# A change to a kernel

A Trainium2 kernel in Tile. Each change is traced through the code before it is run; then its result is given, and at the end why.

## The inputs

From the reference program:

~~~python
D_MODEL = 1024
BATCH = 1
SEQ = 2048
DEPTH = 1
LRU_WIDTH = D_MODEL
LRU_BLOCKS = 16
LRU_BLOCK_W = LRU_WIDTH // LRU_BLOCKS
CONV_WIDTH = 4
LRU_C = 8.0
HEAD_DIM = 64
N_Q_HEADS = 16
N_KV_HEADS = 2
GQA_GROUP = N_Q_HEADS // N_KV_HEADS
ATTN_WIDTH = N_Q_HEADS * HEAD_DIM
KV_WIDTH = N_KV_HEADS * HEAD_DIM
WINDOW = 128
BLOCK = 128
IN_WIDTH = 2 * LRU_WIDTH + ATTN_WIDTH + 2 * KV_WIDTH
MIX_WIDTH = LRU_WIDTH + ATTN_WIDTH
D_FF = 4 * D_MODEL
EPS = 1e-6
NEG_INF = -1e30
kernel_name = "hymba_rglru_swa_sink_hybrid"
_drawn_inputs = setup_inputs
def setup_inputs(seed: int = 0) -> dict:
    key = jax.random.key(seed)
    ks = jax.random.split(key, 24)
    f32 = jnp.float32
    def nrm(k, shape, scale):
        return jax.random.normal(k, shape, f32) * scale
    def gain(k, n):
        return jnp.ones((DEPTH, n), f32) + 0.02 * jax.random.normal(k, (DEPTH, n), f32)
    x = jax.random.normal(ks[0], (BATCH, SEQ, D_MODEL), f32)
    base = jax.random.uniform(ks[9], (DEPTH, LRU_WIDTH), f32, minval=0.9, maxval=0.999)
    s = base ** (1.0 / LRU_C)
    lru_lambda = jnp.log(s) - jnp.log1p(-s)
    return {
        "x": x,
        "norm_mix_g": gain(ks[1], D_MODEL),
        "w_in": nrm(ks[2], (DEPTH, D_MODEL, IN_WIDTH), D_MODEL ** -0.5),
        "conv_w": nrm(ks[3], (DEPTH, CONV_WIDTH, LRU_WIDTH), CONV_WIDTH ** -0.5),
        "conv_b": nrm(ks[4], (DEPTH, LRU_WIDTH), 0.02),
        "w_gate_a": nrm(ks[5], (DEPTH, LRU_BLOCKS, LRU_BLOCK_W, LRU_BLOCK_W), LRU_BLOCK_W ** -0.5),
        "b_gate_a": nrm(ks[6], (DEPTH, LRU_WIDTH), 0.02),
        "w_gate_x": nrm(ks[7], (DEPTH, LRU_BLOCKS, LRU_BLOCK_W, LRU_BLOCK_W), LRU_BLOCK_W ** -0.5),
        "b_gate_x": nrm(ks[8], (DEPTH, LRU_WIDTH), 0.02),
        "lru_lambda": lru_lambda,
        "attn_sinks": nrm(ks[10], (DEPTH, N_Q_HEADS), 0.5),
        "lru_out_g": gain(ks[11], LRU_WIDTH),
        "attn_out_g": gain(ks[12], ATTN_WIDTH),
        "w_out": nrm(ks[13], (DEPTH, MIX_WIDTH, D_MODEL), MIX_WIDTH ** -0.5),
        "norm_mlp_g": gain(ks[14], D_MODEL),
        "w_mlp_up": nrm(ks[15], (DEPTH, D_MODEL, D_FF), D_MODEL ** -0.5),
        "w_mlp_down": nrm(ks[16], (DEPTH, D_FF, D_MODEL), D_FF ** -0.5),
        "norm_final_g": jnp.ones((D_MODEL,), f32) + 0.02 * jax.random.normal(ks[17], (D_MODEL,), f32),
    }
def setup_inputs(seed=0):
    import zlib
    import numpy as np
    out = dict(_drawn_inputs(seed))
    spreads = {}
    factors = {'b_gate_a': 8.0,
     'b_gate_x': 8.0,
     'attn_sinks': 8.0,
     'lru_out_g': 5.394,
     'attn_out_g': 5.409,
     'norm_mlp_g': 3.805,
     'norm_final_g': 2.88}
    for name, (base, spread) in spreads.items():
        noise = np.random.default_rng([zlib.crc32(name.encode()), seed]).standard_normal(out[name].shape)
        drawn = base * np.exp(spread * noise) if base else spread * noise
        out[name] = __import__('jax').numpy.asarray(drawn.astype(out[name].dtype))
    for name, factor in factors.items():
        out[name] = (out[name] * factor).astype(out[name].dtype)
    return out
~~~

## The kernel

This version passes the check below.

~~~python
from contextlib import ExitStack
import concourse.bass as bass
import concourse.tile as tile
from concourse import mybir
from concourse.masks import make_identity
from concourse._compat import with_exitstack
F32 = mybir.dt.float32
F32R = mybir.dt.float32r
F16 = mybir.dt.float16
BF16 = mybir.dt.bfloat16
AF = mybir.ActivationFunctionType
ALU = mybir.AluOpType
AX = mybir.AxisListType
PSUM = bass.MemoryType.PSUM
P = 128
SEQ = 2048
D = 1024
KT = D // P
T = 1024
NCH = SEQ // T
NT = T // P
HALF = 512
NF = 4 * D // P
HD = 64
WIN = 128
EPS = 1e-6
NEG = -1e30
PSCALE = 32768.0
V_CW, V_CB, V_BA, V_BX, V_LAM, V_LG, V_AG = 0, 4, 5, 6, 7, 8, 9
@with_exitstack
def hybrid_block_kernel(
    ctx: ExitStack,
    tc: tile.TileContext,
    x: bass.AP,
    w_in: bass.AP,
    w_out: bass.AP,
    w_up: bass.AP,
    w_down: bass.AP,
    w_gate: bass.AP,
    vecs: bass.AP,
    sinks: bass.AP,
    g_mix: bass.AP,
    g_mlp: bass.AP,
    g_fin: bass.AP,
    out: bass.AP,
):
    nc = tc.nc
    act = nc.scalar
    dve = nc.vector
    pe = nc.tensor
    def f32(ap):
        return ap.bitcast(F32)
    const = ctx.enter_context(tc.tile_pool(name="const", bufs=1))
    hpool = ctx.enter_context(tc.tile_pool(name="hpool", bufs=4))
    wr = ctx.enter_context(tc.tile_pool(name="wr", bufs=4))
    ws = ctx.enter_context(tc.tile_pool(name="ws", bufs=5))
    gpool = ctx.enter_context(tc.tile_pool(name="gpool", bufs=1))
    small = ctx.enter_context(tc.tile_pool(name="small", bufs=4))
    upool = ctx.enter_context(tc.tile_pool(name="upool", bufs=1))
    mmp = ctx.enter_context(tc.tile_pool(name="mmp", bufs=1, space=PSUM))
    hbp = ctx.enter_context(tc.tile_pool(name="hbp", bufs=1, space=PSUM))
    def U(i, name, dt=F32, shape=(P, D)):
        return upool.tile(list(shape), dt, name=name, tag=f"u{i}")
    def bank(i, name, shape=(P, HALF)):
        if i < 2:
            return hbp.tile(list(shape), F32, name=name, tag="b01", bufs=2)
        return hbp.tile(list(shape), F32, name=name, tag=f"b{i}")
    def pair(i, name):
        return [bank(2 * i, name), bank(2 * i + 1, name)]
    mm_next = [0]
    def mm(name, i=None):
        if i is None:
            i = mm_next[0]
            mm_next[0] ^= 1
        return mmp.tile([P, D], F32, name=name, tag=f"mm{i}")
    def mm_halves(name):
        ps = mm(name)
        return [ps[:, :HALF], ps[:, HALF:]]
    X1_SLOT = (0, 1, 2, 6, 5, 7, 3, 4)
    ident = const.tile([P, P], F32, name="ident")
    make_identity(nc, ident)
    vec = const.tile([P, 10, KT], F32, name="vec")
    snk = const.tile([P, 16], F32, name="snk")
    epst = const.tile([P, 1], F32, name="epst")
    nc.gpsimd.memset(epst, EPS)
    warm = const.tile([P, 1], F32, name="warm")
    act.activation(warm, epst, AF.Sqrt)
    masks = []
    for i in range(2):
        mk = const.tile([P, 2 * P], F32, name=f"mask{i}")
        nc.gpsimd.memset(mk, 0.0 if i == 0 else NEG)
        if i == 0:
            nc.gpsimd.affine_select(out=mk[:, :P], in_=mk[:, :P], compare_op=ALU.is_gt,
                                    fill=NEG, base=0, pattern=[[1, P]], channel_multiplier=-1)
        else:
            nc.gpsimd.memset(mk[:, P:], 0.0)
        nc.gpsimd.affine_select(out=mk[:, P:], in_=mk[:, P:], compare_op=ALU.is_ge,
                                fill=NEG, base=0, pattern=[[-1, P]], channel_multiplier=1)
        masks.append(mk)
    kcar = const.tile([P, 2, 2, 2 * P], F32R, name="kcar")
    vcar = const.tile([P, 3, P], BF16, name="vcar")
    halo = const.tile([P, KT, 3], F32, name="halo")
    hcar = const.tile([P, KT], F32, name="hcar")
    dve.memset(f32(kcar), 0.0)
    for t_ in (vcar, halo, hcar):
        dve.memset(t_, 0.0)
    gd = const.tile([P, 2, 2, P], F32R, name="gd")
    dve.memset(f32(gd), 0.0)
    def split_weight(src, slots=None):
        raw = wr.tile([P, D], F32, name="wraw", tag="wr")
        nc.sync.dma_start(raw, src)
        if slots is None:
            hi, lo = [ws.tile([P, D], F32R, name=n_, tag="ws") for n_ in ("whi", "wlo")]
        else:
            hi, lo = U(slots[0], "whi", F32R), U(slots[1], "wlo", F32R)
        act.activation(hi, raw, AF.Copy)
        dve.tensor_tensor(lo, raw, f32(hi), op=ALU.subtract)
        return hi, lo
    def rstd_of(ss, n, nm):
        r = small.tile([P, n], F32, name="rs_" + nm, tag="rs_" + nm)
        act.activation(r, ss, AF.Sqrt, scale=1.0 / D, bias=epst)
        dve.reciprocal(r, r)
        return r
    def sumsq(src, nm):
        ss = small.tile([P, 1], F32, name="ss_" + nm, tag="ss_" + nm)
        junk = small.tile([P, D], BF16, name="junk", tag="junk", bufs=1)
        act.activation(junk, src, AF.Square, accum_out=ss)
        return ss
    def new_h():
        return [[hpool.tile([P, KT, HALF], F32R, name="ht", tag="ht") for _ in range(2)]
                for _ in range(2)]
    def norm_a(src, xn, g, nm):
        r = rstd_of(sumsq(src, nm), 1, nm)
        dve.scalar_tensor_tensor(out=xn, in0=src, scalar=r, in1=g, op0=ALU.mult, op1=ALU.mult)
    def norm_b(xn, ht, t, ps=None):
        ps = ps or mm_halves("tps")
        n, tt = divmod(t, NT // 2)
        for m in range(2):
            o = ps[m].rearrange("p (k n) -> p k n", k=KT // 2)
            for k in range(KT // 2):
                kk = m * KT // 2 + k
                pe.transpose(o[:, k, :], xn[:, kk * P:(kk + 1) * P], ident)
            hi = ht[n][0][:, m * KT // 2:(m + 1) * KT // 2, tt * P:(tt + 1) * P]
            lo = ht[n][1][:, m * KT // 2:(m + 1) * KT // 2, tt * P:(tt + 1) * P]
            act.activation(hi, o, AF.Copy)
            dve.tensor_tensor(lo, o, f32(hi), op=ALU.subtract)
    def proj_mm(ps, w, ht, ns, ks=range(KT)):
        for k in ks:
            for m in ns:
                pe.matmul(ps[m], w[0][:, k * P:(k + 1) * P], ht[m][0][:, k, :], start=(k == 0), stop=False)
                pe.matmul(ps[m], w[0][:, k * P:(k + 1) * P], ht[m][1][:, k, :], start=False, stop=False)
            for m in ns:
                pe.matmul(ps[m], w[1][:, k * P:(k + 1) * P], ht[m][0][:, k, :], start=False,
                          stop=(k == KT - 1))
    def proj_T(src, ht, i=None):
        w = split_weight(src)
        ps = mm("pps", i)
        proj_mm((ps[:, :HALF], ps[:, HALF:]), w, ht, (0, 1))
        return ps
    def proj_T2(srcs, ht, w=None, ps=None):
        w = w or [split_weight(s) for s in srcs]
        ps = ps or [mm_halves("pps") for _ in w]
        for n in range(2):
            for i in range(2):
                proj_mm(ps[i], w[i], ht, (n,))
        return ps
    def load_g(src):
        g = gpool.tile([P, D], F32, name="g", tag="g")
        nc.sync.dma_start(g, src)
        return g
    def stage1(c):
        ht = new_h()
        xs = {}
        def load(t, g):
            xt = U(8 + t, "xt") if c == 0 else wr.tile([P, D], F32, name="xt", tag="wr")
            r0 = c * T + t * P
            nc.sync.dma_start(xt, x[r0:r0 + P, :])
            if g is None:
                g = load_g(g_mix)
            norm_a(xt, xt, g, "mix")
            xs[t] = xt
            return g
        def steps():
            g = None
            for t in range(2):
                g = load(t, g)
            for t in range(NT):
                if t + 2 < NT:
                    load(t + 2, g)
                norm_b(xs.pop(t), ht, t)
                yield
        return ht, steps()
    hn, steps = stage1(0)
    for t, _ in enumerate(steps):
        if t == 2:
            wkv = [split_weight(w_in[KT * 3 + i]) for i in range(2)]
            nc.sync.dma_start(vec, vecs)
            nc.sync.dma_start(snk, sinks)
    for c in range(NCH):
        ssat = const.tile([P, KT, NT], F32, name=f"ssat{c}", tag="ssat")
        ydr = [tc.dram_tile([P, T], F32, name=f"ydr{c}_{j}") for j in range(KT)]
        kps = mm("kps", 1)
        vps = pair(0, "vps")
        if c > 0:
            wkv = [split_weight(w_in[KT * 3 + i]) for i in range(2)]
        proj_T2(None, hn, wkv, ((kps[:, :HALF], kps[:, HALF:]), vps))
        vt = U(8, "vt")
        for m in range(2):
            act.activation(vt[:, m * HALF:(m + 1) * HALF], vps[m], AF.Copy)
        kd = [[U((0, 1, 2, 6)[2 * kv + p_], "kd", F32R) for p_ in range(2)] for kv in range(2)]
        for kv in range(2):
            khi, klo = kd[kv]
            s_ = slice(kv * HD, kv * HD + HD)
            o_ = slice((1 - kv) * HD, (1 - kv) * HD + HD)
            act.activation(khi[s_, :], kps[s_, :], AF.Copy)
            act.activation(khi[o_, :], kps[s_, :], AF.Copy)
            dve.tensor_tensor(klo[s_, :], kps[s_, :], f32(khi[s_, :]), op=ALU.subtract)
            dve.tensor_tensor(klo[o_, :], kps[s_, :], f32(khi[s_, :]), op=ALU.subtract)
            for p_ in range(2):
                act.activation(kcar[:, kv, p_, P:], f32(kd[kv][p_][:, :P]), AF.Copy)
        def keys(kv, p_, b):
            return kcar[:, kv, p_, :] if b == 0 else kd[kv][p_][:, (b - 1) * P:(b + 1) * P]
        vpt = (U(5, "vpa", BF16, (P, 5, 3, P)), U(7, "vpb", BF16, (P, 4, 3, P)))
        def vblk(b):
            return vpt[0][:, b] if b < 5 else vpt[1][:, b - 5]
        act.activation(vblk(0), vcar, AF.Copy)
        for hf in range(2):
            tp = bank(2, "vtp", (P, 4, P))
            for b in range(4):
                pe.transpose(tp[:, b, :], vt[:, (hf * 4 + b) * P:(hf * 4 + b + 1) * P], ident)
            vd = vpt[0][:, 1:5] if hf == 0 else vpt[1]
            act.activation(vd[:, :, 0, :], tp, AF.Copy)
            vr = U(3 + hf, "vr", F32, (P, 4, P))
            dve.tensor_tensor(vr, tp, vd[:, :, 0, :], op=ALU.subtract)
            dve.tensor_copy(vd[:, :, 1, :], vr)
            dve.tensor_tensor(vd[:, :, 2, :], vr, vd[:, :, 1, :], op=ALU.subtract)
        if c + 1 < NCH:
            act.activation(vcar, vblk(NT), AF.Copy)
        def new_q(j):
            w = split_weight(w_in[16 + j])
            ps = mm("qps", j % 2)
            def piece(i):
                n, k = divmod(i, 4)
                proj_mm((ps[:, :HALF], ps[:, HALF:]), w, hn, (n,), (2 * k, 2 * k + 1))
            def done():
                qs = [U((16, 8, 9, 10)[(2 * j + hh) % 4], "qs", F32R) for hh in range(2)]
                for hh in range(2):
                    s_ = slice(hh * HD, hh * HD + HD)
                    o_ = slice((1 - hh) * HD, (1 - hh) * HD + HD)
                    act.activation(qs[hh][s_, :], ps[s_, :], AF.Copy, scale=0.125)
                    dve.scalar_tensor_tensor(out=qs[hh][o_, :], in0=ps[s_, :], scalar=0.125,
                                             in1=f32(qs[hh][s_, :]), op0=ALU.mult, op1=ALU.subtract)
                return qs
            return piece, done
        class Head:
            def __init__(self, h, q, yq):
                self.h, self.q, self.yq = h, q, yq
                self.kv = h // 8
                hh = h % 2
                self.st = [U(11 + 2 * hh + i, "st", F32, (P, 4, 2 * P)) for i in range(2)]
                self.mx = small.tile([P, NT], F32, name="mx")
                self.ls = small.tile([P, NT], F32, name="ls")
            def p_of(self, b):
                return self.st[b // 4][:, b % 4, :]
            def scores(self, p):
                sc = bank(0, "sc", (P, 2, 2 * P))
                for i in range(2):
                    b = 2 * p + i
                    for pt in range(2):
                        pe.matmul(sc[:, i, :], self.q[:, b * P:(b + 1) * P],
                                  keys(self.kv, pt, b), start=(pt == 0), stop=(pt == 1))
                for i in range(2):
                    b = 2 * p + i
                    mk = masks[1] if (c == 0 and b == 0) else masks[0]
                    dve.tensor_tensor_reduce(out=self.p_of(b), in0=sc[:, i, :], in1=mk, scale=1.0,
                                             scalar=snk[:, self.h:self.h + 1], op0=ALU.add, op1=ALU.max,
                                             accum_out=self.mx[:, b:b + 1])
                m2 = self.mx[:, 2 * p:2 * p + 2]
                dve.tensor_scalar(m2, m2, -1.0, None, op0=ALU.mult)
                for i in range(2):
                    b = 2 * p + i
                    act.activation(self.p_of(b), self.p_of(b), AF.Exp, bias=self.mx[:, b:b + 1],
                                   accum_out=self.ls[:, b:b + 1])
            def sums(self):
                es = small.tile([P, NT], F32, name="es")
                act.activation(es, self.mx, AF.Exp, bias=snk[:, self.h:self.h + 1])
                dve.tensor_tensor(self.ls, self.ls, es, op=ALU.add)
                dve.tensor_scalar(self.ls, self.ls, PSCALE, None, op0=ALU.mult)
                dve.reciprocal(self.ls, self.ls)
            def values(self, p):
                if p == 0:
                    self.av = bank(3, "av", (P, NT, HD))
                tp = bank(2, "tp", (P, 4, P))
                for i in range(2):
                    for k in range(2):
                        pe.transpose(tp[:, 2 * i + k, :], self.p_of(2 * p + i)[:, k * P:(k + 1) * P], ident)
                pf = U(20 + p % 2, "pf", F16, (P, 2, 4, P))
                phi, plo = pf[:, 0], pf[:, 1]
                act.activation(phi, tp, AF.Copy, scale=PSCALE)
                dve.scalar_tensor_tensor(out=plo, in0=tp, scalar=PSCALE, in1=phi,
                                         op0=ALU.mult, op1=ALU.subtract)
                for i in range(2):
                    b = 2 * p + i
                    nmm = 0
                    for k in range(2):
                        for (pp_, parts) in ((plo, (0, 1)), (phi, (0, 1, 2))):
                            for v_ in parts:
                                pe.matmul(self.av[:, b, :], pp_[:, 2 * i + k, :],
                                          vblk(b + k)[:, v_, self.kv * HD:(self.kv + 1) * HD],
                                          start=(nmm == 0), stop=(nmm == 9))
                                nmm += 1
                if p == 3:
                    rb = self.ls.unsqueeze(2).to_broadcast([P, NT, HD])
                    hh = self.h % 2
                    dve.tensor_tensor(self.yq[:, :, hh * HD:(hh + 1) * HD], self.av, rb, op=ALU.mult)
        def flip(j, yq):
            yt = U(15, "yt")
            for hf in range(2):
                tp = bank(2, "ytp", (P, 4, P))
                for b in range(4):
                    junk = small.tile([P, P], BF16, name="junkq", tag="junkq", bufs=1)
                    act.activation(junk, yq[:, hf * 4 + b, :], AF.Square,
                                   accum_out=ssat[:, j, hf * 4 + b:hf * 4 + b + 1])
                    pe.transpose(tp[:, b, :], yq[:, hf * 4 + b, :], ident)
                act.activation(yt[:, hf * HALF:(hf + 1) * HALF], tp, AF.Copy)
            nc.gpsimd.dma_start(ydr[j], yt)
        NH = 2 * KT
        qs, yqs, heads = {}, {}, {}
        piece, done = new_q(0)
        for i in range(8):
            piece(i)
        qs[0] = done()
        piece, done = new_q(1)
        for i in range(4):
            piece(i)
        for s in range(NH + 1):
            j = s // 2
            if s < NH:
                if s % 2 == 0:
                    yqs[j] = U(3 + j % 2, "yq", F32, (P, NT, P))
                heads[s] = Head(s, qs[j][s % 2], yqs[j])
            if s % 2 == 1 and (s + 3) // 2 < KT:
                piece, done = new_q((s + 3) // 2)
            for p in range(4):
                if s < NH:
                    heads[s].scores(p)
                    if p == 3:
                        heads[s].sums()
                if s > 0:
                    heads[s - 1].values(p)
                    if p == 1 and s % 2 == 1 and s > 1:
                        flip(j - 1, yqs[j - 1])
                if (s + (3 if s % 2 else 2)) // 2 < KT:
                    piece(p if s % 2 else 4 + p)
                    if s % 2 == 0 and p == 3:
                        qs[(s + 2) // 2] = done()
        flip(KT - 1, yqs[KT - 1])
        ss8 = small.tile([P, NT], F32, name="ss8")
        dve.tensor_reduce(ss8, ssat.rearrange("p j t -> p t j"), axis=AX.X, op=ALU.add)
        r_at = rstd_of(ss8, NT, "at")
        if c + 1 < NCH:
            for kv in range(2):
                for p_ in range(2):
                    act.activation(kcar[:, kv, p_, :P], f32(kd[kv][p_][:, T - P:]), AF.Copy)
        if c == 0:
            cpos = const.tile([P, KT], F32, name="cpos")
            cneg = const.tile([P, KT], F32, name="cneg")
            c2 = const.tile([P, KT], F32, name="c2")
            lam = vec[:, V_LAM, :]
            def ctile(nm):
                return small.tile([P, KT], F32, name=nm, tag="c_" + nm, bufs=1)
            sneg = ctile("sneg")
            dve.tensor_scalar(sneg, lam, -1.0, None, op0=ALU.mult)
            aab = ctile("aab")
            dve.tensor_tensor(aab, lam, sneg, op=ALU.min)
            zz = ctile("zz")
            act.activation(zz, aab, AF.Exp)
            ww = ctile("ww")
            dve.tensor_scalar(ww, zz, 2.0, None, op0=ALU.add)
            dve.reciprocal(ww, ww)
            dve.tensor_tensor(ww, ww, zz, op=ALU.mult)
            w2 = ctile("w2")
            dve.tensor_tensor(w2, ww, ww, op=ALU.mult)
            ac = ctile("ac")
            dve.tensor_scalar(ac, w2, 1.0 / 17, 1.0 / 15, op0=ALU.mult, op1=ALU.add)
            for n in (13, 11, 9, 7, 5, 3, 1):
                dve.tensor_tensor(ac, ac, w2, op=ALU.mult)
                dve.tensor_scalar(ac, ac, 1.0 / n, None, op0=ALU.add)
            dve.tensor_tensor(ac, ac, ww, op=ALU.mult)
            dve.tensor_scalar(sneg, sneg, 0.0, 8.0, op0=ALU.max, op1=ALU.mult)
            dve.scalar_tensor_tensor(out=cpos, in0=ac, scalar=16.0, in1=sneg, op0=ALU.mult, op1=ALU.add)
            dve.tensor_scalar(cneg, cpos, -1.0, None, op0=ALU.mult)
            dve.tensor_scalar(c2, cpos, -2.0, None, op0=ALU.mult)
        yls = [None] * KT
        accq = U(4, "accq")
        def split_at(ys, i):
            y = U(16 + i % 2, "yre")
            nc.sync.dma_start(y, ydr[i])
            split_y(ys, i, y, V_AG)
        def split_wo(i):
            return split_weight(w_out[(i + KT) % (2 * KT)], ((16, 17) if i == 12 else None, None, (18, 21), (20, 19))[i % 4])
        def lru_a(j, xps):
            def vcol(i):
                return vec[:, i, j:j + 1]
            wgr = small.tile([P, 2, HD], F32, name="wgr", tag="wgr", bufs=2)
            nc.sync.dma_start(wgr, w_gate[j])
            for s in range(2):
                s_ = slice(s * HD, s * HD + HD)
                act.activation(gd[s_, 0, :, s_], wgr[s_], AF.Copy)
                dve.tensor_tensor(gd[s_, 1, :, s_], wgr[s_], f32(gd[s_, 0, :, s_]), op=ALU.subtract)
            xc = U((16, 20)[j % 2], "xc")
            act.activation(xc, xps, AF.Identity, scale=vcol(V_CW + 3), bias=vcol(V_CB))
            for d in (1, 2, 3):
                w = vcol(V_CW + 3 - d)
                dve.scalar_tensor_tensor(out=xc[:, d:], in0=xps[:, :T - d], scalar=w, in1=xc[:, d:],
                                         op0=ALU.mult, op1=ALU.add)
                dve.scalar_tensor_tensor(out=xc[:, :d], in0=halo[:, j, 3 - d:], scalar=w, in1=xc[:, :d],
                                         op0=ALU.mult, op1=ALU.add)
            dve.tensor_copy(halo[:, j, :], xps[:, T - 3:])
            xhi = U((17, 21)[j % 2], "xhi", F32R)
            xlo = U(18, "xlo", F32R)
            act.activation(xhi, xc, AF.Copy)
            dve.tensor_tensor(xlo, xc, f32(xhi), op=ALU.subtract)
            return [xc, xhi, xlo]
        def lru_b(j, parts):
            xc, xhi, xlo, ge = parts
            odd = j % 2
            def vcol(i):
                return vec[:, i, j:j + 1]
            r_ = U((0, 5)[odd], "r")
            i_ = U((1, 6)[odd], "i")
            for g, gt in ((0, r_), (1, i_)):
                for m, o in enumerate(pair(1, "gps")):
                    hs = slice(m * HALF, (m + 1) * HALF)
                    pe.matmul(o, gd[:, 0, g, :], xhi[:, hs], start=True, stop=False)
                    pe.matmul(o, gd[:, 0, g, :], xlo[:, hs], start=False, stop=False)
                    pe.matmul(o, gd[:, 1, g, :], xhi[:, hs], start=False, stop=True)
                    act.activation(gt[:, hs], o, AF.Sigmoid, bias=vcol(V_BA + g))
            th = U((2, 7)[odd], "th")
            act.activation(th, r_, AF.Tanh, scale=cpos[:, j:j + 1])
            a_ = U(3, "a")
            act.activation(a_, r_, AF.Exp, scale=cneg[:, j:j + 1])
            act.activation(r_, r_, AF.Exp, scale=c2[:, j:j + 1])
            dve.scalar_tensor_tensor(out=th, in0=r_, scalar=1.0, in1=th, op0=ALU.add, op1=ALU.mult)
            act.activation(th, th, AF.Sqrt)
            dve.tensor_tensor(i_, i_, xc, op=ALU.mult)
            dve.tensor_tensor(i_, i_, th, op=ALU.mult)
            dve.tensor_tensor_scan(out=r_, data0=a_, data1=i_, initial=hcar[:, j:j + 1],
                                   op0=ALU.mult, op1=ALU.add)
            dve.tensor_copy(hcar[:, j:j + 1], r_[:, T - 1:T])
            yls[j] = U(8 + j, "yl")
            dve.tensor_tensor(yls[j], r_, ge, op=ALU.mult)
            if j == 0:
                act.activation(accq, yls[j], AF.Square)
            else:
                act.activation(th, yls[j], AF.Square)
                dve.tensor_tensor(accq, accq, th, op=ALU.add)
        def split_y(ys, j, y, gi):
            gcol = vec[:, gi, j:j + 1]
            for n in range(2):
                ysl = y[:, n * HALF:(n + 1) * HALF]
                act.activation(ys[n][0][:, j, :], ysl, AF.Copy, scale=gcol)
                dve.scalar_tensor_tensor(out=ys[n][1][:, j, :], in0=ysl, scalar=gcol,
                                         in1=f32(ys[n][0][:, j, :]), op0=ALU.mult, op1=ALU.subtract)
        def gate(j):
            w = split_weight(w_in[8 + j])
            ps = pair(0, "gpps")
            if j < KT - 1:
                proj_mm(ps, w, hn, (0, 1))
            else:
                for n in range(2):
                    proj_mm(ps, w, hn, (n,))
            ge = U(15 if j % 2 and j < KT - 1 else 19, "ge")
            for m in range(2):
                act.activation(ge[:, m * HALF:(m + 1) * HALF], ps[m], AF.Gelu_apprx_tanh)
            return ge
        parts = lru_a(0, proj_T(w_in[0], hn, 0))
        parts.append(gate(0))
        for j in range(KT):
            if j == KT - 1:
                ys = new_h()
                wo = []
                for i in range(3):
                    split_at(ys, i)
                    wo.append(split_wo(i))
            lru_b(j, parts)
            if j + 1 < KT:
                parts = lru_a(j + 1, proj_T(w_in[j + 1], hn, j % 2))
                parts.append(gate(j + 1))
        ss8 = small.tile([P, NT], F32, name="ss8l")
        for hf in range(2):
            tp = bank(2 + hf, "sqt", (P, 4, P))
            for b in range(4):
                pe.transpose(tp[:, b, :], accq[:, (hf * 4 + b) * P:(hf * 4 + b + 1) * P], ident)
            dve.tensor_reduce(ss8[:, hf * 4:hf * 4 + 4], tp, axis=AX.X, op=ALU.add)
        r_lr = rstd_of(ss8, NT, "lr")
        x1 = []
        for t in range(NT):
            xt = U(X1_SLOT[t], "x1")
            r0 = c * T + t * P
            nc.gpsimd.dma_start(xt, x[r0:r0 + P, :])
            x1.append(xt)
        hm = None
        for grp in range(2):
            if grp == 1:
                ys = new_h()
                for j in range(KT):
                    split_y(ys, j, yls[j], V_LG)
            rr = r_lr if grp else r_at
            for k0, kn in (((0, 3), (3, 3), (6, 2)), ((0, 4), (4, 4)))[grp]:
                wk = wo or [split_wo(grp * KT + k0 + k) for k in range(kn)]
                wo = None
                last = grp == 1 and k0 == 4
                if last:
                    wu = []
                    g2 = load_g(g_mlp)
                for t in range(NT):
                    n, tt = divmod(t, NT // 2)
                    if last:
                        ps = pair(t % 2, "ops")
                    else:
                        ps = mm_halves("ops") if t % 3 else pair(0, "ops")
                    for k in range(kn):
                        yh = ys[n][0][:, k0 + k, tt * P:(tt + 1) * P]
                        ylo = ys[n][1][:, k0 + k, tt * P:(tt + 1) * P]
                        for (a_, b_) in ((yh, 0), (yh, 1), (ylo, 0)):
                            for m in range(2):
                                hs = slice(m * HALF, (m + 1) * HALF)
                                pe.matmul(ps[m], a_, wk[k][b_][:, hs],
                                          start=(k == 0 and a_ is yh and b_ == 0),
                                          stop=(k == kn - 1 and a_ is ylo))
                    for m in range(2):
                        xs_ = x1[t][:, m * HALF:(m + 1) * HALF]
                        dve.scalar_tensor_tensor(out=xs_, in0=ps[m], scalar=rr[:, t:t + 1], in1=xs_,
                                                 op0=ALU.mult, op1=ALU.add)
                    if grp == 0 and k0 == 0 and t < KT - 3:
                        split_at(ys, 3 + t)
                    if last and t in (3, 6):
                        wu.append(split_weight(w_up[len(wu)]))
                    if last:
                        if hm is None:
                            hm = new_h()
                        xn = wr.tile([P, D], F32, name="xn", tag="wr")
                        norm_a(x1[t], xn, g2, "mlp")
                        norm_b(xn, hm, t, pair(t % 2, "tps") if t >= 6 else None)
        def relu2(f, ps):
            s = U(20 + f % 2, "s")
            if isinstance(ps, list):
                for m in range(2):
                    act.activation(s[:, m * HALF:(m + 1) * HALF], ps[m], AF.Relu)
            else:
                act.activation(s, ps, AF.Relu)
            act.activation(s, s, AF.Square)
            hi = U(8 + 2 * (f % 4), "fhi", F32R)
            lo = U(9 + 2 * (f % 4), "flo", F32R)
            dve.tensor_copy(hi, s)
            dve.tensor_tensor(lo, s, f32(hi), op=ALU.subtract)
            return hi, lo
        def up2(f):
            if f == 0 or f + 2 == NF:
                return [relu2(f + i, ps) for i, ps in enumerate(proj_T2((w_up[f], w_up[f + 1]), hm, wu if f == 0 else None))]
            return [relu2(f + i, proj_T(w_up[f + i], hm)) for i in range(2)]
        def down(f0, ffs, steps, fin):
            wk = [split_weight(w_down[f0 + k], (16 + 2 * k, 17 + 2 * k)) for k in range(2)]
            if fin:
                g3 = load_g(g_fin)
            for t in range(NT):
                if steps is not None:
                    next(steps)
                ps = pair(t % 2, "dps")
                for k in range(2):
                    for (a, b_) in ((0, 0), (0, 1), (1, 0)):
                        a_ = ffs[k][a][:, t * P:(t + 1) * P]
                        for m in range(2):
                            hs = slice(m * HALF, (m + 1) * HALF)
                            pe.matmul(ps[m], a_, wk[k][b_][:, hs],
                                      start=(k == 0 and a == 0 and b_ == 0), stop=(k == 1 and a == 1))
                for m in range(2):
                    xs_ = x1[t][:, m * HALF:(m + 1) * HALF]
                    dve.tensor_tensor(xs_, ps[m], xs_, op=ALU.add)
                if fin:
                    r = rstd_of(sumsq(x1[t], "fin"), 1, "fin")
                    dve.scalar_tensor_tensor(out=x1[t], in0=x1[t], scalar=r, in1=g3,
                                             op0=ALU.mult, op1=ALU.mult)
                    r0 = c * T + t * P
                    (nc.sync if c + 1 == NCH else nc.gpsimd).dma_start(out[r0:r0 + P, :], x1[t])
        steps = None
        prev = up2(0)
        for f0 in range(0, NF, 2):
            cur = prev
            if f0 + 2 < NF:
                prev = up2(f0 + 2)
            if f0 + 4 == NF and c + 1 < NCH:
                hn, steps = stage1(c + 1)
            down(f0, cur, steps, f0 + 2 == NF)
            steps = None
def _layout(inputs):
    import numpy as np
    def f(n):
        return np.asarray(inputs[n])
    def cols(w, n):
        return w.reshape(KT, P, n, P).transpose(2, 1, 0, 3).reshape(n, P, D)
    def ch(v):
        return v.reshape(KT, P).T
    def bc(v):
        return np.broadcast_to(v.reshape(1, -1), (P, v.size))
    cw = f("conv_w")[0]
    vecs = np.stack(
        [ch(cw[k]) for k in range(4)]
        + [ch(f(n)[0]) for n in ("conv_b", "b_gate_a", "b_gate_x", "lru_lambda", "lru_out_g", "attn_out_g")],
        axis=1,
    )
    wg = np.stack([f("w_gate_a")[0].reshape(KT, P, HD), f("w_gate_x")[0].reshape(KT, P, HD)], axis=2)
    return [
        ("x", f("x")[0]),
        ("w_in", cols(f("w_in")[0], 26)),
        ("w_out", f("w_out")[0].reshape(16, P, D)),
        ("w_up", cols(f("w_mlp_up")[0], NF)),
        ("w_down", f("w_mlp_down")[0].reshape(NF, P, D)),
        ("w_gate", wg),
        ("vecs", vecs),
        ("sinks", bc(f("attn_sinks")[0])),
        ("g_mix", bc(f("norm_mix_g")[0])),
        ("g_mlp", bc(f("norm_mlp_g")[0])),
        ("g_fin", bc(f("norm_final_g"))),
    ]
def kernel(**inputs):
    import numpy as _np
    import concourse.bacc as _bacc
    import concourse.tile as _tile
    from concourse import mybir as _mybir
    from concourse.bass_utils import run_bass_kernel_spmd as _run
    nc = _bacc.Bacc("TRN2", target_bir_lowering=False, num_devices=1)
    arrays, args = {}, []
    for name, a in _layout(inputs):
        a = _np.ascontiguousarray(a)
        arrays[f"in_{name}_dram"] = a
        args.append(nc.dram_tensor(f"in_{name}_dram", a.shape, _mybir.dt.from_np(a.dtype), kind="ExternalInput").ap())
    args.append(nc.dram_tensor("out_0_dram", (SEQ, D), _mybir.dt.float32, kind="ExternalOutput").ap())
    with _tile.TileContext(nc) as tc:
        hybrid_block_kernel(tc, *args)
    r = _run(nc, [arrays], core_ids=[0])
    return r.results[0]["out_0_dram"].reshape(1, SEQ, D)
~~~

## The check

Each version is built for the chip and then run in the instruction-level simulator with its race detector on. The run must end, and the outputs must be finite and agree with the reference within bounds. A version can fail by a data race, a semaphore race, a deadlock, NaN or inf, wrong values, a read of memory that it has not written, or a refusal by the build. The simulator fills memory that was never written with NaN and refuses most reads of bytes that still belong to an earlier tile. Tile gives a tile its slot at its first write; tiles of one tag take their slots in the order in which the code first writes them, while other ready work may be reordered; a deadlock over slots is found when the kernel is built.

## Change 1, to the kernel above

~~~diff
--- before.py
+++ after.py
@@ -47,7 +47,15 @@
     nc = tc.nc
     act = nc.scalar
     dve = nc.vector
-    pe = nc.tensor
+    class TensorE:
+        pinned = False
+        def matmul(self, *args, **kw):
+            return self.issue(nc.tensor.matmul(*args, **kw))
+        def transpose(self, *args, **kw):
+            return self.issue(nc.tensor.transpose(*args, **kw))
+        def issue(self, ins):
+            return tc.keep_in_program_order(ins) if self.pinned else ins
+    pe = TensorE()
     def f32(ap):
         return ap.bitcast(F32)
     const = ctx.enter_context(tc.tile_pool(name="const", bufs=1))
@@ -287,18 +295,20 @@
                 dve.tensor_tensor(self.ls, self.ls, es, op=ALU.add)
                 dve.tensor_scalar(self.ls, self.ls, PSCALE, None, op0=ALU.mult)
                 dve.reciprocal(self.ls, self.ls)
-            def values(self, p):
+            def probs(self, p):
                 if p == 0:
                     self.av = bank(3, "av", (P, NT, HD))
                 tp = bank(2, "tp", (P, 4, P))
                 for i in range(2):
                     for k in range(2):
                         pe.transpose(tp[:, 2 * i + k, :], self.p_of(2 * p + i)[:, k * P:(k + 1) * P], ident)
-                pf = U(20 + p % 2, "pf", F16, (P, 2, 4, P))
-                phi, plo = pf[:, 0], pf[:, 1]
+                self.pf = U(20 + p % 2, "pf", F16, (P, 2, 4, P))
+                phi, plo = self.pf[:, 0], self.pf[:, 1]
                 act.activation(phi, tp, AF.Copy, scale=PSCALE)
                 dve.scalar_tensor_tensor(out=plo, in0=tp, scalar=PSCALE, in1=phi,
                                          op0=ALU.mult, op1=ALU.subtract)
+            def values(self, p):
+                phi, plo = self.pf[:, 0], self.pf[:, 1]
                 for i in range(2):
                     b = 2 * p + i
                     nmm = 0
@@ -324,6 +334,59 @@
                     pe.transpose(tp[:, b, :], yq[:, hf * 4 + b, :], ident)
                 act.activation(yt[:, hf * HALF:(hf + 1) * HALF], tp, AF.Copy)
             nc.gpsimd.dma_start(ydr[j], yt)
+        def lru_a(j, xps):
+            def vcol(i):
+                return vec[:, i, j:j + 1]
+            wgr = small.tile([P, 2, HD], F32, name="wgr", tag="wgr", bufs=2)
+            nc.sync.dma_start(wgr, w_gate[j])
+            for s in range(2):
+                s_ = slice(s * HD, s * HD + HD)
+                act.activation(gd[s_, 0, :, s_], wgr[s_], AF.Copy)
+                dve.tensor_tensor(gd[s_, 1, :, s_], wgr[s_], f32(gd[s_, 0, :, s_]), op=ALU.subtract)
+            xc = U((16, 20)[j % 2], "xc")
+            act.activation(xc, xps, AF.Identity, scale=vcol(V_CW + 3), bias=vcol(V_CB))
+            for d in (1, 2, 3):
+                w = vcol(V_CW + 3 - d)
+                dve.scalar_tensor_tensor(out=xc[:, d:], in0=xps[:, :T - d], scalar=w, in1=xc[:, d:],
+                                         op0=ALU.mult, op1=ALU.add)
+                dve.scalar_tensor_tensor(out=xc[:, :d], in0=halo[:, j, 3 - d:], scalar=w, in1=xc[:, :d],
+                                         op0=ALU.mult, op1=ALU.add)
+            dve.tensor_copy(halo[:, j, :], xps[:, T - 3:])
+            xhi = U((17, 21)[j % 2], "xhi", F32R)
+            xlo = U(18, "xlo", F32R)
+            act.activation(xhi, xc, AF.Copy)
+            dve.tensor_tensor(xlo, xc, f32(xhi), op=ALU.subtract)
+            return [xc, xhi, xlo]
+        def new_x(j):
+            w = split_weight(w_in[j])
+            ps = mm("xps", j % 2)
+            def piece(i):
+                proj_mm((ps[:, :HALF], ps[:, HALF:]), w, hn, (0, 1), (i,))
+            return piece, lambda: lru_a(j, ps)
+        def new_gate(j):
+            w = split_weight(w_in[8 + j])
+            if j == 0:
+                ps = mm("gpps", 1)
+                ps = [ps[:, :HALF], ps[:, HALF:]]
+            else:
+                ps = pair(0, "gpps")
+            def piece(i):
+                if j < KT - 1:
+                    proj_mm(ps, w, hn, (0, 1), (i,))
+                else:
+                    n, k = divmod(i, 4)
+                    proj_mm(ps, w, hn, (n,), (2 * k, 2 * k + 1))
+            def done():
+                ge = U(15 if j % 2 and j < KT - 1 else 19, "ge")
+                for m in range(2):
+                    act.activation(ge[:, m * HALF:(m + 1) * HALF], ps[m], AF.Gelu_apprx_tanh)
+                return ge
+            return piece, done
+        def whole(new):
+            piece, done = new
+            for i in range(8):
+                piece(i)
+            return done()
         NH = 2 * KT
         qs, yqs, heads = {}, {}, {}
         piece, done = new_q(0)
@@ -333,27 +396,43 @@
         piece, done = new_q(1)
         for i in range(4):
             piece(i)
+        xps = lru_in = gps = None
         for s in range(NH + 1):
             j = s // 2
             if s < NH:
                 if s % 2 == 0:
                     yqs[j] = U(3 + j % 2, "yq", F32, (P, NT, P))
                 heads[s] = Head(s, qs[j][s % 2], yqs[j])
-            if s % 2 == 1 and (s + 3) // 2 < KT:
-                piece, done = new_q((s + 3) // 2)
+            if s % 2 == 1:
+                if j + 2 < KT:
+                    piece, done = new_q(j + 2)
+                else:
+                    piece, done = (new_x if j + 2 == KT else new_gate)(0)
+            pe.pinned = 0 < s
+            late = None
             for p in range(4):
                 if s < NH:
                     heads[s].scores(p)
                     if p == 3:
                         heads[s].sums()
+                if late is not None:
+                    heads[s - 1].values(late)
                 if s > 0:
-                    heads[s - 1].values(p)
+                    heads[s - 1].probs(p)
+                    late = p
                     if p == 1 and s % 2 == 1 and s > 1:
                         flip(j - 1, yqs[j - 1])
-                if (s + (3 if s % 2 else 2)) // 2 < KT:
-                    piece(p if s % 2 else 4 + p)
-                    if s % 2 == 0 and p == 3:
-                        qs[(s + 2) // 2] = done()
+                piece(p if s % 2 else 4 + p)
+            if s > 0:
+                heads[s - 1].values(3)
+            pe.pinned = False
+            if s % 2 == 0:
+                if j + 1 < KT:
+                    qs[j + 1] = done()
+                elif j + 1 == KT:
+                    lru_in = done()
+                else:
+                    lru_in.append(done())
         flip(KT - 1, yqs[KT - 1])
         ss8 = small.tile([P, NT], F32, name="ss8")
         dve.tensor_reduce(ss8, ssat.rearrange("p j t -> p t j"), axis=AX.X, op=ALU.add)
@@ -399,29 +478,6 @@
             split_y(ys, i, y, V_AG)
         def split_wo(i):
             return split_weight(w_out[(i + KT) % (2 * KT)], ((16, 17) if i == 12 else None, None, (18, 21), (20, 19))[i % 4])
-        def lru_a(j, xps):
-            def vcol(i):
-                return vec[:, i, j:j + 1]
-            wgr = small.tile([P, 2, HD], F32, name="wgr", tag="wgr", bufs=2)
-            nc.sync.dma_start(wgr, w_gate[j])
-            for s in range(2):
-                s_ = slice(s * HD, s * HD + HD)
-                act.activation(gd[s_, 0, :, s_], wgr[s_], AF.Copy)
-                dve.tensor_tensor(gd[s_, 1, :, s_], wgr[s_], f32(gd[s_, 0, :, s_]), op=ALU.subtract)
-            xc = U((16, 20)[j % 2], "xc")
-            act.activation(xc, xps, AF.Identity, scale=vcol(V_CW + 3), bias=vcol(V_CB))
-            for d in (1, 2, 3):
-                w = vcol(V_CW + 3 - d)
-                dve.scalar_tensor_tensor(out=xc[:, d:], in0=xps[:, :T - d], scalar=w, in1=xc[:, d:],
-                                         op0=ALU.mult, op1=ALU.add)
-                dve.scalar_tensor_tensor(out=xc[:, :d], in0=halo[:, j, 3 - d:], scalar=w, in1=xc[:, :d],
-                                         op0=ALU.mult, op1=ALU.add)
-            dve.tensor_copy(halo[:, j, :], xps[:, T - 3:])
-            xhi = U((17, 21)[j % 2], "xhi", F32R)
-            xlo = U(18, "xlo", F32R)
-            act.activation(xhi, xc, AF.Copy)
-            dve.tensor_tensor(xlo, xc, f32(xhi), op=ALU.subtract)
-            return [xc, xhi, xlo]
         def lru_b(j, parts):
             xc, xhi, xlo, ge = parts
             odd = j % 2
@@ -462,20 +518,7 @@
                 act.activation(ys[n][0][:, j, :], ysl, AF.Copy, scale=gcol)
                 dve.scalar_tensor_tensor(out=ys[n][1][:, j, :], in0=ysl, scalar=gcol,
                                          in1=f32(ys[n][0][:, j, :]), op0=ALU.mult, op1=ALU.subtract)
-        def gate(j):
-            w = split_weight(w_in[8 + j])
-            ps = pair(0, "gpps")
-            if j < KT - 1:
-                proj_mm(ps, w, hn, (0, 1))
-            else:
-                for n in range(2):
-                    proj_mm(ps, w, hn, (n,))
-            ge = U(15 if j % 2 and j < KT - 1 else 19, "ge")
-            for m in range(2):
-                act.activation(ge[:, m * HALF:(m + 1) * HALF], ps[m], AF.Gelu_apprx_tanh)
-            return ge
-        parts = lru_a(0, proj_T(w_in[0], hn, 0))
-        parts.append(gate(0))
+        parts = lru_in
         for j in range(KT):
             if j == KT - 1:
                 ys = new_h()
@@ -485,8 +528,8 @@
                     wo.append(split_wo(i))
             lru_b(j, parts)
             if j + 1 < KT:
-                parts = lru_a(j + 1, proj_T(w_in[j + 1], hn, j % 2))
-                parts.append(gate(j + 1))
+                parts = whole(new_x(j + 1))
+                parts.append(whole(new_gate(j + 1)))
         ss8 = small.tile([P, NT], F32, name="ss8l")
         for hf in range(2):
             tp = bank(2 + hf, "sqt", (P, 4, P))
~~~

### Trace

1. Hunks, in the diff's order.
- `TensorE` wraps `nc.tensor.matmul` and `nc.tensor.transpose`. While `pinned` is set, each result goes through `tc.keep_in_program_order`.
- `Head.values` splits into `probs` (bank tag `b2`, slots `u20`/`u21`) and `values` (bank tag `b3`), joined by `self.pf`.
- `lru_a` moves up unchanged. `new_x` uses mm0/mm1; `new_gate` uses mm1 for j = 0 and `b01` otherwise; `whole` is new.
- The head loop places `values` one step late, and steps 13 to 16 now carry x(0) and gate(0).
- The old `lru_a`, `gate` and first `parts` lines go. The later loop calls `whole(new_x(j + 1))` and `whole(new_gate(j + 1))`.

2. Wrapper. `pe = TensorE()` receives the same positional and keyword arguments and forwards them. `pe.pinned = 0 < s` sets an instance attribute, and `pe.pinned = False` clears it before `done()`. The only two methods called on `pe` are `matmul` and `transpose`, and no caller uses the returned value. The body of `tc.keep_in_program_order` is left out; its name and use say that it orders TensorE instructions as written. Whether that order can be met is tested in step 6.

3. Could `values(late)` read the wrong `pf`?
- At p = 0, `late` is None, so `scores(0)` is followed by `probs(0)`, which sets `self.pf` on u20, and then `late = 0`.
- At p = 1, `values(0)` runs before `probs(1)` replaces `self.pf` with the u21 tile.
- At p = 3, `values(2)` precedes `probs(3)`. After the loop `values(3)` reads u21.
- All of these are on `heads[s - 1]`, so the next head's `self.pf` is a different attribute. At s = 0 `late` stays None, so `heads[-1]` is never looked up. At s = 16 the scores are skipped and `heads[15]` gets all four.

Slots: `probs(2)` takes u20 after `values(0)` has been written, and `probs(0)` of the next s takes u20 after `values(2)`. The bytes read are always those of the right p.

4. `av`, `ls` and `yq`. `self.av` is created in `probs(0)` but first written in `values(0)` at p = 1. The previous head's `values(3)`, which reads its `av`, was written at the end of the previous s. So `b3` turns over in order. `ls` for `heads[s - 1]` is finished by `sums()` at p = 3 of the earlier step, before the `rb` read. `yq` of j−1 gets its second half in `values(3)` of head 2j−1, at the end of s = 2j; `flip(j - 1, ...)` comes at s = 2j+1, p = 1. `flip` therefore reads a full tile.

5. Pieces, by trips.
- s = 0: `piece(4 + p)` is q(1), pieces 4 to 7; `done()` gives `qs[1]`, since j+1 = 1.
- s = 1: j = 0, `new_q(2)`, pieces 0 to 3; s = 2 finishes it.
- s = 11: j = 5, `new_q(7)`; s = 12 gives `qs[7]`.
- s = 13: j = 6, j+2 = 8 = KT, `new_x(0)`; at s = 14, j+1 = 8 and `lru_in = done()`.
- s = 15: j = 7, `new_gate(0)`; at s = 16, j = 8 and `lru_in.append(done())`.

x(0) and gate(0) use one k per piece, eight pieces, so `start=(k == 0)` and `stop=(k == KT - 1)` each occur once per bank. Each half of an mm tile is a separate 2 KiB bank. By the Trainium skill's PSUM page, a first matmul clears only its own bank, so the two open halves do not disturb each other. Nothing else writes mm0 or mm1 between pieces. For gate(7), `divmod(i, 4)` runs all of n = 0 and then n = 1, two k per piece, as the old branch did.

6. Can pinned order wait on itself through a slot? The test is whether each tile's first write comes after every access to its slot's previous owner, in written order.
- `b2`: `probs(1)` transposes, then two reads; `flip` takes it twice with a copy after each; `probs(2)` follows. In order.
- `b01`: inside the pinned stretch only `sc` uses it, and each `sc` is read within `scores`. gate(0), which stays open over two steps, avoids this tag through `mm("gpps", 1)`.
- mm0: q(6) ends with its `done()` at s = 10; x(0) starts at s = 13. mm1: q(7) ends at s = 12; gate(0) starts at s = 15.
- `st` u11 to u14: head s reuses the slots of head s−2, whose last reader is `probs(3)` in step s−1.
- `ws`, five slots: a pair per weight, the previous pair fully used one step before the next is drawn from.

All close in written order. Since the written order is itself feasible, holding TensorE to it adds no cycle; the other engines still take only ready work. Instructions outside the stretch, such as `flip(KT - 1, ...)`, come later on each tag.

7. Early `lru_a(0)` at s = 14: does it take live slots? `xc` is u16, `xhi` u17, `xlo` u18. The q slots are `(16, 8, 9, 10)[(2 * j + hh) % 4]`: q(6) holds u16 and u8, q(7) holds u9 and u10. The last readers of q(6) are the scores of head 13 at s = 13. Heads 14 and 15 use u9 and u10, so u16 is free. u17, u18 and u19 have no attention user; the previous chunk's `down` weights on u16 to u19 were written and read earlier. `ge(0)` goes to u19, and `yt` of `flip` stays on u15. `ge(1)` on u15 follows `flip(7)`.

8. Inputs of `lru_a(0)`: `vec` was loaded at t = 2 of the first stage, `halo` and `gd` are zeroed at the start, and `wgr` is loaded inside. It uses neither `cpos` nor `cneg`, which are still made later, before `lru_b(0)`. For c = 1, `halo[:, 0]` holds chunk 0's tail from its own `lru_a(0)`, and `gd` was last read by `lru_b(7)` of c = 0. Every byte has its writer first.

9. Later loop. x(1) now goes to mm1 (`j % 2` with j = 1) where the old call gave mm0. Its slot waits for gate(0)'s Gelu reads, written earlier. x(2) on mm0 follows x(0)'s readers. gate(1) takes `pair(0)`, after the last `sc`. `lru_b(j)` reads `gd` and `xlo` before `lru_a(j + 1)` rewrites them, because `whole(new_x(j + 1))` comes after `lru_b(j, parts)`. `parts` has four entries: three from `lru_a` plus `ge`. `ys = new_h()` at j = 7 comes after gate(7), the last reader of `hn`, which ran at j = 6.

10. Operands and space. No operand kind changes: the TensorE destinations stay in PSUM, `xps` is still one [128, 1024] PSUM tile read by ScalarE and VectorE, and no pool gains a tag or a buffer. `gps` is assigned and never used. `lru_a`, `new_x` and `new_gate` are defined before the head loop calls them.

11. Weighing. No stale read, open-group clash or backward slot wait was found. The riskiest new access is `lru_a(0)` writing u16 to u18 during heads 14 and 13; it is closed by `(16, 8, 9, 10)[(2 * j + hh) % 4]`, which puts q(7) on u9 and u10. The remaining doubt is the unseen `keep_in_program_order`. The forecast is a pass.

Verdict before the run: it passes the check (chance of passing: 88 in 100).

### Result

The version passed the check.

## Why change 1 passed

A near version deadlocked:

~~~text
DeadlockException: Deadlock detected!
Tile g_10481 (needed by I-10482, InstDMACopy from kernel.py::177) is waiting for a slot of tag 'g' (without tag= or offset=, a tile's tag is its name) of pool 'gpool' (bufs=1); all of that tag's slots are held by g_6115.
Tile wgr_4420 (needed by I-4421, InstDMACopy from kernel.py::341) is waiting for a slot of tag 'wgr' (without tag= or offset=, a tile's tag is its name) of pool 'small' (bufs=2); all of that tag's slots are held by wgr_4080, wgr_4250.
Tile sc_3584 (needed by I-3585, InstMatmult from kernel.py::53) is waiting for a slot of tag 'b01' of pool 'hbp' (bufs=2); all of that tag's slots are held by gpps_3557, gpps_3558.
[cut]
~~~

From that version to this one:

~~~diff
--- before.py
+++ after.py
@@ -366,5 +366,9 @@
         def new_gate(j):
             w = split_weight(w_in[8 + j])
-            ps = pair(0, "gpps")
+            if j == 0:
+                ps = mm("gpps", 1)
+                ps = [ps[:, :HALF], ps[:, HALF:]]
+            else:
+                ps = pair(0, "gpps")
             def piece(i):
                 if j < KT - 1:
~~~

The tightest place is gate(0), which now stays open over two head steps: pieces 0 to 3 at s = 15, pieces 4 to 7 at s = 16, and the Gelu reads only in `done()` after that. Meanwhile every `scores(p)` needs a slot of tag `b01` for `sc`, and that tag has `bufs=2`. The lines that keep it right are `if j == 0:` and `ps = mm("gpps", 1)`. They put gate(0) on `mm1`, which q(7) left at s = 12 and nothing else takes before `done()`.

The near version ran `ps = pair(0, "gpps")` for every j. The message names the pair: `sc_3584` waits for `b01`, whose slots are held by `gpps_3557` and `gpps_3558`. By the code, `piece(0)` at s = 15 takes both slots, and `scores(1)` is the next user. The gpps slots come free only after the Gelu reads, which need pieces written after that `sc`. With `pe.pinned` true, TensorE likely may not run those pieces ahead of the waiting score matmul, so the cycle closes. The waits for `wgr` and `g` are likely downstream of it.

For j > 0 the pair is safe: `whole` issues all eight pieces and `done()` with no `sc` between. The deciding rule, a slot held until its last reader, comes from the message and the code.

On a chip. No chip run of this version is shown, and a pass in the simulator leaves that open.

The trace in hindsight. The forecast was right. Step 6 decided it: "gate(0), which stays open over two steps, avoids this tag" is exactly the line that separates this version from the deadlocked one. Step 6 is false in one place: "Instructions outside the stretch, such as `flip(KT - 1, ...)`, come later on each tag". The pinned stretch starts at s = 1, so the s = 0 scores on `b01` and the eight pieces of q(0) on mm0 lie outside it and come earlier; the conclusion survives, since those owners' readers are also written earlier. Recounted and sound: q(6) ends at s = 10, q(7) at s = 12, and q(7) sits on u9 and u10. Steps 2 and 6 rest on the left-out body of `tc.keep_in_program_order`; the pass settles that doubt for the build and simulator only.

To carry over. When a projection is spread in pieces between other users of PSUM tags and TensorE is pinned to written order, list every tag first written between the first piece and the final read, and check that the open accumulator does not hold all the slots of any of them.
